# A change to a kernel

A Trainium2 kernel in raw Bass. Each change is traced through the code before it is run; then its result is given, and at the end why.

## The inputs

From the reference program:

~~~python
D_MODEL = 1024
BATCH = 1
SEQ = 256
DEPTH = 1
NSA_HEADS = 8
NSA_KV_GROUPS = 2
NSA_HEADS_PER_GROUP = NSA_HEADS // NSA_KV_GROUPS
NSA_HEAD_DIM = 64
CMP_BLOCK = 32
CMP_STRIDE = 16
CMP_RATIO = CMP_BLOCK // CMP_STRIDE
CMP_HIDDEN = 256
SLC_BLOCK = 64
SLC_TOPK = 16
WINDOW = 512
Q_BLOCK = 128
GLA_HEADS = 4
GLA_KEY_DIM = 64
GLA_VAL_DIM = 128
GLA_RANK = 16
GLA_TAU = 16.0
GLA_CHUNK = 64
MOE_GROUPS = 4
MOE_EXPERTS_PER_GROUP = 8
MOE_N_EXPERTS = MOE_GROUPS * MOE_EXPERTS_PER_GROUP
MOE_TOPK = 2
MOE_D_FF = 512
ROPE_THETA = 10000.0
EPS = 1e-6
NEG_INF = -1e30
FORCED_SCORE = 1e4
NSA_Q_W = NSA_HEADS * NSA_HEAD_DIM
NSA_KV_W = NSA_KV_GROUPS * NSA_HEAD_DIM
GLA_QK_W = GLA_HEADS * GLA_KEY_DIM
GLA_V_W = GLA_HEADS * GLA_VAL_DIM
IN_SPLITS = (NSA_Q_W,) + (NSA_KV_W,) * 6 + (3 * NSA_HEADS, GLA_QK_W, GLA_QK_W, GLA_V_W, GLA_RANK, GLA_V_W, D_MODEL, D_MODEL)
IN_WIDTH = sum(IN_SPLITS)
DEPTH_2 = 2
GRID_W = 64
CTX_LEN = 256
NORM_EPS = 1e-6
HEAD_DIM = 64
A_HEADS = 8
def setup_inputs(seed=0):
    out = dict(first_inputs(seed))
    for name, value in second_inputs(seed + 1).items():
        if name != "x":
            out[name + "_2"] = value
    return out
def setup_inputs(seed=0):
    import zlib
    import numpy as np
    out = dict(_drawn_inputs(seed))
    spreads = {}
    factors = {'cmp_pos_k': 8.0,
     'cmp_b1_k': 8.0,
     'cmp_b2_k': 8.0,
     'cmp_pos_v': 3.959,
     'cmp_b1_v': 8.0,
     'cmp_b2_v': 5.321,
     'gla_norm_g': 3.635,
     'b_grp': 3.368,
     'b_exp': 6.514,
     'g_final': 2.736,
     'ada_b_2': 7.038,
     'norm_g_2': 8.0,
     'a_sink_2': 8.0,
     'b_q_norm_g_2': 8.0,
     'b_w_uq_2': 4.258,
     'b_kv_norm_g_2': 8.0,
     'c_rpb_2': 8.0}
    for name, (base, spread) in spreads.items():
        noise = np.random.default_rng([zlib.crc32(name.encode()), seed]).standard_normal(out[name].shape)
        drawn = base * np.exp(spread * noise) if base else spread * noise
        out[name] = __import__('jax').numpy.asarray(drawn.astype(out[name].dtype))
    for name, factor in factors.items():
        out[name] = (out[name] * factor).astype(out[name].dtype)
    return out
~~~

## The kernel

This version passes the check below. Parts that the changes do not touch are left out, as marked.

~~~python
from collections import namedtuple
from contextlib import ExitStack
import numpy as np
import concourse.bass as bass
from concourse import mybir
from concourse.alu_op_type import AluOpType as ALU
F32 = mybir.dt.float32
F32R = mybir.dt.float32r
I32 = mybir.dt.int32
U32 = mybir.dt.uint32
ACT = mybir.ActivationFunctionType
X = mybir.AxisListType.X
# ... lines 13 to 15 left out
GROUP = 4
# ... lines 17 to 27 left out
Tile = namedtuple("Tile", "v src full n slot")
# ... lines 29 to 41 left out
        self.ps, self.full, self.evac = ps, full, evac
# ... lines 43 to 92 left out
def rows_at(v, n):
    if isinstance(v, tuple):
# ... lines 95 to 107 left out
class Weights:
    def __init__(self, views, sems, source, over):
        self.views, self.sems, self.source, self.over = views, sems, source, over
        self.ring, self.side = None, ""
        self.fours, self.context = None, None
        self.n = [0] * len(views)
        self.tiles, self.order, self.last, self.ahead_of, self.fresh = {}, [], {}, {}, {}
        self.done, self.ends = {}, {}
    def take(self, name):
        ring = self.fours if name[0] in "GUD" else self.context if self.context and name.startswith("ctx/") else self.ring
        key, src, i = (self.side, name), self.source[name.split("/")[-1]], ring.next()
        if isinstance(self.views[i], tuple):
            self.n[i] += 16 * len(self.views[i])
            v, s, at = [], [], 0
            for y in self.views[i]:
                x = y.shape[1] // src.shape[2]
                v.append(shaped(y, (src.shape[0], x, src.shape[2])))
                s.append(src[:, at:at + x, :])
                at += x
            self.tiles[key] = Tile(tuple(v), tuple(s), self.sems[i], self.n[i], i)
        else:
            self.n[i] += 16
            self.tiles[key] = Tile(shaped(self.views[i], src.shape), src, self.sems[i], self.n[i], i)
# ... lines 131 to 153 left out
def build(nc, d, out):
    with ExitStack() as ctx:
        sems = {}
        def sem(name):
            if name not in sems:
                sems[name] = ctx.enter_context(nc.semaphore(name))
            return sems[name]
        def sb(name, shape, dt=F32):
            return ctx.enter_context(nc.sbuf_tensor(name, shape, dt))
        ps = [ctx.enter_context(nc.psum_tensor(f"ps{i}", [128, 512], F32)) for i in range(8)]
# ... lines 164 to 184 left out
        class Region:
            def __init__(self, lo, hi):
                self.at, self.hi = lo, hi
            def __call__(self, name, shape, dt=F32):
# ... lines 189 to 191 left out
                with ExitStack() as s:
                    if self.at:
                        s.enter_context(nc.sbuf_tensor(f"under_{name}", [128, self.at], F32))
# ... lines 195 to 306 left out
        grows = grow[:, :, :].rearrange("p i (m n) -> p i m n", m=2)
        xsm = xs[:, :, :].rearrange("p i (m n) -> p i m n", m=2)
        Q, E, go = la, tmp, q
        rsrow, gateT = cum[:, 0, :], tmp[0:56, 0, :]
        hsum = bT[:, 0, :]
        vcd, cmpT = yn[0:120, 0, :], yn[0:120, 1, 0:256].rearrange("p (i t) -> p i t", i=2)
        ynT, ogT = qT, kT
        grown = bP[:, 0:2, :].rearrange("p a n -> p (a n)")
        kd = [bS[:, i, 0:256].rearrange("p (g a r) -> p g a r", g=2, a=2) for i in range(2)]
        rows = cq[:, :, :].rearrange("p i n -> p (i n)")[:, 0:768].rearrange("p (i h r) -> p i h r", i=2, h=4)
        nsink = rs
        ZT1 = xs[:, :, :].rearrange("p i n -> p (i n)").rearrange("p (k t) -> p k t", k=8)
        A_, V_, G_ = (Steps(None, sem(f"{n}_step")) for n in ("act", "dve", "pool"))
        source = {"sm": d["w_sm"]}
        def quarters(name, src):
            for c in range(4):
                source[f"{name}.{c}"] = src[:, 2 * c:2 * c + 2, :]
        def square(name, w, rows="(p k) n -> p k n"):
            w = w.rearrange(rows, k=8)
            for c in range(2):
                quarters(f"{name}{c}", w[:, :, 512 * c:512 * c + 512])
        for n in ("gqk", "gv", "q", "kv", "gr", "cq", "kva", "qa", "za", "zb"):
            quarters(n, d["w_" + n])
        for x in range(2):
            for c in range(2):
                quarters(f"m{x}{c}", d["w_m"][2 * x + c])
        square("out", d["w_out"])
        square("bo", d["ab_out_w"], "(k p) n -> p k n")
        square("co", d["c_out_w"], "(k p) n -> p k n")
        for j in range(8):
            quarters(f"c{j}", d["w_c"][j])
        for c in range(4):
            if c < 2:
                source[f"kvc.{c}"] = d["w_kvc"][:, 4 * c:4 * c + 4, :]
            source[f"w1k.{c}"] = d["w1k"][:, 4 * c:4 * c + 4, :]
            source[f"w1v.{c}"] = d["w1v"][:, 4 * c:4 * c + 4, :]
            for x in range(2):
                source[f"bias{c}.{x}"] = d["bias"][c // 2][:, 4 * (c % 2) + 2 * x:4 * (c % 2) + 2 * x + 2, :]
        for l in range(2):
            for c in range(6):
                quarters(f"ada{l}{c}", d["w_ada"][l, c])
        for n, rows_ in (("nsa", "(k p) n -> p k n"), ("gla", "(p k) n -> p k n")):
            for c in range(2):
                for x in range(2):
                    source[f"p{n}{c}.{x}"] = d["w_proj_" + n].rearrange(rows_, k=4)[:, 2 * x:2 * x + 2, c * 512:c * 512 + 512]
        for k in range(3):
            source[f"uq.{k}"] = d["b_w_uq"].rearrange("(p k) n -> p k n", k=3)[:, k:k + 1, :]
        for k in range(2):
            source[f"ukv.{k}"] = d["b_w_ukv"].rearrange("(p k) n -> p k n", k=2)[:, k:k + 1, :]
        for x in range(32):
            y, a = x // GROUP, x % GROUP
# ... lines 358 to 364 stand in the diff
        lev0, amask0 = const_o["lev"][0], const_o["amask"][0]
        ring += [rt[:, :, :].rearrange("p a b -> p (a b)"), cst[:, lev0:lev0 + SLOT], cst[:, amask0:amask0 + SLOT]]
        EXTRA, EXTRA_FOUR = (28, 29, 30, 31), 32
        CONTEXT, FOURS, ONCE_FOURS = (12, 19, 20, 21), (EXTRA_FOUR, 13, 14, 15), (16, 17, 18, 33, 35)
        EARLY_FOURS = (17, 18)
        TWO_HALVES, GROW, PIECES = 33, 34, 35
        w_full = [sem(f"w{i}") for i in range(len(ring))]
        OTHER = {22 + x: 13 + x for x in range(6)}
        over = {13: (0, 1, 2, 3), 14: (4, 5, 6, 7), 15: (8, 9, 10, 11)}
        over.update({22 + x: (2 + x,) for x in range(6)})
        extra = [Region(EXTRA_AT + x * SLOT, EXTRA_AT + 4 * SLOT)(f"w_{EXTRA[x]}", [128, SLOT]) for x in range(4)]
        extra.append(Region(EXTRA_AT, EXTRA_AT + 4 * SLOT)(f"w_{EXTRA_FOUR}", [128, 4 * SLOT]))
        over[EXTRA_FOUR] = EXTRA
        extra.append((grow[:, :, :].rearrange("p i n -> p (i n)"), bSPT[:, 3:7, :].rearrange("p i n -> p (i n)")))
        extra.append(growc)
        extra.append((vT[:, 4:8, :].rearrange("p k t -> p (k t)"), junk, *(places_[:, i, 16:32, :].rearrange("p e j -> p (e j)") for i in range(2)),
                      ckc[:, :, :].rearrange("p i n -> p (i n)"), cqc[:, :, :].rearrange("p i n -> p (i n)")[:, 0:512]))
        W = Weights([x if isinstance(x, tuple) else x[:, :] for x in ring + ring[2:8] + extra], w_full + w_full[13:19] + [sem(f"w{x}") for x in (*EXTRA, EXTRA_FOUR, TWO_HALVES, GROW, PIECES)], source, over)
        W.ring = Ring(*EXTRA[1:], *range(10), EXTRA[0])
        class Split:
            def __init__(self, tag, ab):
                self.names, self.on_pool, self.ab = [], [], ab
                self.whole = sem(f"{tag}_whole")
                self.parts = [sem(f"{tag}_parts{i}") for i in range(NAB)]
                self.used = sem(f"{tag}_used")
                self.n_used = 0
                self.done = {}
                self.at = {}
            def add(self, name, on_pool=False):
                if name not in self.names:
                    self.names.append(name)
                    self.on_pool.append(on_pool)
                    W[name]
                return self.names.index(name)
            def a(self, j):
                return shaped(self.ab[:, j % NAB, 0, :], W[self.names[j]].v.shape)
            def b(self, j):
                return shaped(self.ab[:, j % NAB, 1, :], W[self.names[j]].v.shape)
            def ready(self, e, j):
                e.wait_ge(self.parts[j % NAB], j // NAB + 1)
            def gone(self, j, ins):
                ins.then_inc(self.used, 1)
                self.n_used += 1
                self.done[j] = (self.used, self.n_used)
        S1, S2 = Split("s1", ab0), Split("s2", ab1)
        def act_splits(e, sp, name, more=0):
            upto = min(sp.names.index(name) + 1 + more, len(sp.names))
            for j in range(sp.at.get("act", 0), upto):
                w = W[sp.names[j]]
                if j >= NAB:
                    e.wait_ge(*sp.done[j - NAB])
# ... lines 416 to 477 left out
        def mm(e, out_, pairs, start=True, stop=True):
            for i, (l, r) in enumerate(pairs):
                ins = e.matmul(out_, l, r, start=start and i == 0, stop=stop and i == len(pairs) - 1)
            return ins
# ... lines 482 to 562 left out
        def pe_attend(e, at, ring_, need):
# ... lines 564 to 566 left out
            for step in range(at.n + 4):
# ... lines 568 to 588 left out
                if 0 <= i < at.n:
# ... lines 590 to 593 left out
                    mm(e, t.ps[:, 0:64], [(at.T[:, i % 3, j * 128:(j + 1) * 128], v) for j, v in enumerate(u["v"])]).then_inc(t.full, 1)
        def dve_attend(e, at, steps, bias_ready=None):
            for step in range(at.n + 4):
                yield
                i = step - 1 + at.soon
                if 0 <= i < at.n:
# ... lines 600 to 607 left out
                    elif u["mode"] == "biased":
# ... lines 609 to 621 left out
                    elif u["mode"] == "biased":
# ... lines 623 to 635 left out
        def act_attend(e, at):
            for step in range(at.n + 4):
                yield
                i = step - 1 + at.soon
                if 0 <= i < at.n:
# ... lines 641 to 649 left out
                    else:
                        src = at.S[:, i % 2, 0:nk] if u["mode"] == "masked" else t.ps[:, 0:nk]
                        ins = e.activation(p[:, 0:nk], src, ACT.Exp, bias=m[:, 1:2], scale=sc, accum_out=m[:, 2:3])
                        if u["mode"] == "plain":
                            ins.then_inc(t.evac, 1)
                        elif not at.sink:
# ... lines 656 to 799 left out
        def act_pairs(e, at, more=None):
            for step in range(at.n + 1):
                if step < at.n:
                    m = st[:, step % 4, :]
                    for hp in range(2):
# ... lines 805 to 810 left out
                        src = bS[:, hp, :] if at.masked else t.ps[:, :]
                        ins = e.activation(bP[:, u % 3, :], src, ACT.Exp, bias=m[:, hp:hp + 1], scale=-1.0, accum_out=m[:, 2 + hp:3 + hp])
# ... lines 813 to 961 left out
        def pe_decayed(e, ring):
# ... lines 963 to 995 left out
            for i in range(2):
                t = bank.take(ring, "gla_o")
                free(e, t)
                for hh in range(4):
# ... lines 1000 to 1003 left out
                    ins = mm(e, t.ps[:, v], pairs)
# ... lines 1005 to 1235 left out
        def pe_first(e):
# ... lines 1237 to 1332 left out
            for m in range(2):
# ... lines 1334 to 1338 left out
                for g in range(2):
                    ins = mm(e, t.ps[0:15, g * 64:g * 64 + 64], [(hid[:, m, c, 15 * g:15 * g + 15], w2[:, c, :]) for c in range(2)])
# ... lines 1341 to 1553 left out
        def dve_first(e):
# ... lines 1555 to 1598 left out
            for m, t in enumerate(bank["kvc"]):
# ... lines 1600 to 1606 left out
                for g in range(2):
                    for jp in range(2):
                        p0 = 64 * jp
                        src = bS[p0:p0 + 64, g ^ jp, 0:256].rearrange("p (n s) -> p s n", s=16)
                        for half in range(2):
                            ins = e.tensor_tensor(Bt[p0:p0 + 64, m, 8 * half:8 * half + 8, 15 * g:15 * g + 15], src[:, jp:16:2, half:half + 15],
# ... lines 1613 to 2207 left out
        GROUPS = 32 // GROUP
# ... lines 2209 to 2216 left out
        def pe_route(e, steps):
# ... lines 2218 to 2220 left out
            for i in range(2):
# ... lines 2222 to 2225 left out
                mm(e, t.ps[:, 0:128], [(vT[:, k, i * 128:(i + 1) * 128], wr[k]) for k in range(8)]).then_inc(t.full, 1)
# ... lines 2227 to 2230 left out
            mm(e, t.ps[:, 0:32], [(C("before"), A[:, 0, :])])
            mm(e, t.ps[:, 32:64], [(C("ones"), A[:, 0, :]), (C("before"), A[:, 1, :])])
            mm(e, t.ps[:, 64:96], [(C("ones"), A[:, 0, :]), (C("ones"), A[:, 1, :])]).then_inc(t.full, 1)
# ... lines 2234 to 2269 left out
                chain(e.tensor_tensor(oh, x, top.to_broadcast([128, 2, n]), ALU.is_equal))
                chain(e.tensor_tensor(oh, oh, bc(C("desc")[:, 8 - n:8], 1, 2), ALU.mult))
                chain(e.tensor_reduce(dn[:, :, 0], oh, X, ALU.max))
                chain(e.tensor_tensor(oh, oh, dn.to_broadcast([128, 2, n]), ALU.is_equal))
            chain(e.tensor_reduce(m1[:, :, 0], g4, X, ALU.max))
            e.tensor_tensor(eg, g4, m1.to_broadcast([128, 2, 4]), ALU.subtract).then_inc(lowered, 1)
            first_max(oh4, g4, m1, 4)
            groups = tb_.rearrange("p i (g e) -> p i g e", g=4)
            for i in range(2):
                V_.did(e.tensor_tensor(groups[:, i], e32[:, i], bc(oh4[:, i], 2, 8), ALU.mult))
            V_.after()
            for i in range(2):
                V_.did(e.tensor_reduce(in8[:, i], groups[:, i].rearrange("p g e -> p e g"), X, ALU.add))
            V_.after()
            chain(e.tensor_reduce(ma[:, :, 0], in8, X, ALU.max))
            first_max(oh8, in8, ma, 8)
            chain(e.scalar_tensor_tensor(out=t8, in0=oh8, scalar=NEG, in1=in8, op0=ALU.mult, op1=ALU.add))
            chain(e.tensor_reduce(mb[:, :, 0], t8, X, ALU.max))
            first_max(oh8b, t8, mb, 8)
            e.tensor_tensor(e2, mb, ma, ALU.subtract).then_inc(lowered, 1)
            chain(e.tensor_tensor(t8, oh8, oh8b, ALU.add))
            av = A.rearrange("p i (g e) -> p i g e", g=4)
            e.tensor_tensor(av[:, 0], bc(t8[:, 0], 1, 4), bc(oh4[:, 0], 2, 8), ALU.mult)
            e.tensor_tensor(av[:, 1], bc(t8[:, 1], 1, 4), bc(oh4[:, 1], 2, 8), ALU.mult).then_inc(routing, 1)
            e.wait_ge(route_exp, GROUP_TOP)
            V_.did(e.tensor_reduce(sg[:, :, 0], eg, X, ALU.add))
            e.wait_ge(route_exp, SECOND_TOP)
            chain(e.tensor_scalar(dn, e2, 1.0, None, ALU.add))
            chain(e.tensor_tensor(dn, dn, sg, ALU.mult))
            chain(e.reciprocal(c1, dn))
            chain(e.tensor_tensor(c2, c1, e2, ALU.mult))
            chain(e.tensor_tensor(oh8, oh8, c1.to_broadcast([128, 2, 8]), ALU.mult))
            chain(e.tensor_tensor(oh8b, oh8b, c2.to_broadcast([128, 2, 8]), ALU.mult))
            chain(e.tensor_tensor(oh8, oh8, oh8b, ALU.add))
            cv = comb[:, :, :].rearrange("p i (g e) -> p i g e", g=4)
            e.tensor_tensor(cv[:, 0], bc(oh8[:, 0], 1, 4), bc(oh4[:, 0], 2, 8), ALU.mult)
            e.tensor_tensor(cv[:, 1], bc(oh8[:, 1], 1, 4), bc(oh4[:, 1], 2, 8), ALU.mult).then_inc(routing, 1)
            t = bank["count"][0]
            e.wait_ge(t.full, t.n)
            e.wait_ge(routing, ONEHOT)
            V_.did(e.tensor_reduce(cnt[:, :], t.ps[:, 64:96], X, ALU.max))
            e.scalar_tensor_tensor(out=key[:, :, :], in0=t.ps[:, 0:64].rearrange("p (i e) -> p i e", i=2), scalar=1.0, in1=A,
                                   op0=ALU.add, op1=ALU.mult).then_inc(t.evac, 1)
            V_.after()
            e.tensor_copy(flag[:, :], cnt[0:1, :]).then_inc(routing, 1)
            e.wait_ge(t.evac, t.n)
            dve_places(e, 0)
            some(steps, 4)
        def dve_places(e, x):
            for i in range(2):
                ins = e.tensor_tensor(places_[:, i, x:x + 8, :], bc(C("iota")[:, 0:CAP], 1, 8), bc(key[:, i, x:x + 8], 2, CAP), ALU.is_equal)
# ... lines 2321 to 2326 stand in the diff
            if at <= CTX_LAST:
                return CTX_NORM2 * (at - CTX_FROM) / (CTX_LAST - CTX_FROM)
            return CTX_NORM2 + (CTX_WORK - CTX_NORM2) * (at - CTX_LAST) / (CTX_POINTS - CTX_LAST)
        def pe_sparse(e, steps):
            pace = Pace(steps)
            def gather(p, parts=(0, 4)):
                for k0 in parts:
                    t = sbank.take(MOE, "gather")
                    free(e, t)
                    e.wait_ge(placed, p * GROUP // 8 + 1)
                    e.wait_ge(scaled_h, 2)
                    for k in range(4):
                        ins = mm(e, t.ps[:, k * 128:(k + 1) * 128],
                                 [(xs[:, i, (k0 + k) * 128:(k0 + k + 1) * 128],
                                   places_[:, i, GROUP * p:GROUP * p + GROUP, :].rearrange("p e j -> p (e j)")) for i in range(2)])
                    ins.then_inc(t.full, 1)
            def up(p, n):
                t = sbank.take(MOE, n)
                free(e, t)
                for c in range(4):
                    name = f"{n.upper()}{p}.{c}"
                    if n == "g" and c % 2 == 0:
                        x = sbank["gather"][2 * p + c // 2]
                        e.wait_ge(x.evac, x.n)
                    w = W[name]
                    e.wait_ge(w.full, w.n)
                    for k in range(2):
                        for a in range(GROUP):
                            o = slice(CAP * a, CAP * a + CAP)
                            ins = e.matmul(t.ps[o, :], ve[:, p % 2, 2 * c + k, o], rows_at(w.v, 2 * a + k), start=c + k == 0, stop=c + k == 4)
                    if c < 3:
                        ins.then_inc(up_used, 1)
                        W.release(name, up_used, 6 * p + 3 * (n == "u") + c + 1)
                    else:
                        ins.then_inc(t.full, 1)
                        W.release(name, t.full, t.n)
                    pace.go()
            def put_back(p):
                for x in sbank["weights"][p:p + 1] + sbank["y"][2 * p:2 * p + 2]:
                    e.wait_ge(x.evac, x.n)
                if p == GROUPS - 1:
                    for b in range(4):
                        e.wait_ge(bank.evac[b], bank.n[b])
                    for x in sbank["put"][-4:]:
                        e.wait_ge(x.evac, x.n)
                for i in range(2):
                    for c in range(2):
                        if p < GROUPS - 1:
                            t = sbank.take(MOE, "put")
                            free(e, t)
                            to, done = t.ps, t.full
                        else:
                            to, done = ps[2 * i + c], summed
                        e.matmul(to[:, :], sw[:, p % 2, i * 128:(i + 1) * 128], yk[:, p % 2, c * 512:c * 512 + 512],
                                 start=True, stop=True).then_inc(done, 1)
            def weights(p):
                t = sbank.take(MOE, "weights")
                free(e, t)
                e.wait_ge(weighed, p + 1)
                for i in range(2):
                    ins = e.transpose(t.ps[:, i * 128:(i + 1) * 128], gwt[:, p % 2, i].rearrange("p e j -> p (e j)"), ident)
                ins.then_inc(t.full, 1)
            def down(p):
                x = sbank["turn"][p]
                e.wait_ge(x.evac, x.n)
# ... lines 2392 to 2407 stand in the diff
                        ins.then_inc(down_used, 1)
                        W.release(f"D{p}.{f}", down_used, 3 * p + f + 1)
                    else:
                        W.release(f"D{p}.{f}", t.full, t.n)
                    if p + f == 0:
                        pe_last_quarter(e, "cq", 416)
                    pace.go()
            def pe_idle_last(e, n):
                b = MOE.banks[MOE.at % len(MOE.banks)]
                t = Use(ps[b], sbank.full[b], sbank.evac[b], sbank.n[b] + 1)
                free(e, t)
                pe_idle(e, t, n, LEV)
            def turn(p):
                t, x = sbank.take(MOE, "turn"), sbank["u"][p]
                free(e, t)
                e.wait_ge(x.evac, x.n)
                for f in range(4):
                    ins = e.transpose(t.ps[:, f * 128:(f + 1) * 128], hp_[p % 2][:, f * 128:(f + 1) * 128], ident)
                ins.then_inc(t.full, 1)
            gather(0)
            for p in range(GROUPS):
                up(p, "g")
                if p > 0:
                    put_back(p - 1)
                up(p, "u")
                weights(p)
                if p < GROUPS - 1:
                    gather(p + 1, (0,))
                turn(p)
                if p < GROUPS - 1:
                    gather(p + 1, (4,))
                down(p)
            pace.rest()
            put_back(GROUPS - 1)
        def act_sparse(e, steps):
            pace = Pace(steps)
            for p in range(GROUPS):
                for _ in range(4):
                    pace.follow()
                t = sbank["g"][p]
                e.wait_ge(t.full, t.n)
                if p > 0:
                    x = sbank["u"][p - 1]
                    e.wait_ge(x.evac, x.n)
                e.activation(sl, t.ps[:, :], ACT.Silu).then_inc(t.evac, 1)
                for _ in range(4):
                    pace.follow()
                t = sbank["turn"][p]
                e.wait_ge(t.full, t.n)
                if p >= 2:
                    x = sbank["y"][2 * (p - 2) + 1]
# ... lines 2459 to 2472 left out
        def dve_sparse(e, steps):
# ... lines 2474 to 2495 left out
            for p in range(GROUPS):
# ... lines 2497 to 2518 left out
                if p < GROUPS - 1:
                    gathered(p + 1)
                for _ in range(4):
                    pace.follow()
            pace.rest()
        def pool_sparse(e, steps):
            pace = Pace(steps)
            e.wait_ge(routing, COMBINED)
            for p in range(GROUPS):
                e.wait_ge(placed, p * GROUP // 8 + 1)
                if p >= 2:
                    x = sbank["weights"][p - 2]
                    e.wait_ge(x.full, x.n)
                e.tensor_tensor(gwt[:, p % 2], places_[:, :, GROUP * p:GROUP * p + GROUP, :],
                                bc(comb[:, :, GROUP * p:GROUP * p + GROUP], 3, CAP), ALU.mult).then_inc(weighed, 1)
                for _ in range(12):
                    pace.follow()
            pace.rest()
        dbank = Banks(ps, [None] * 4 + [sem(f"moe_full{i}") for i in range(4)], [None] * 4 + [sem(f"moe_evac{i}") for i in range(4)])
        DENSE = Ring(4, 5, 6, 7)
        d_silu, d_h, d_down = sem("many_silu"), sem("many_h"), sem("many_down")
        combT = bP[0:32, 0, 0:256]
        cb = bP[:, 1, :].rearrange("p (a t) -> p a t", a=2)
        dsl = bP[:, 2, :].rearrange("p (a t) -> p a t", a=2)
        dhT = places_[:, :, :, :].rearrange("p i e j -> p (i e j)").rearrange("p (a f t) -> p a f t", a=2, f=4)
        def pe_dense(e, steps):
            def up(x):
                t = dbank.take(DENSE, "cb")
                free(e, t)
                if x == 0:
                    g = dbank["combT"][0]
                    e.wait_ge(g.evac, g.n)
                e.matmul(t.ps[:, 0:256], ident[0:32, x:x + 1].to_broadcast([32, 128]), combT, start=True, stop=True).then_inc(t.full, 1)
                for c in range(4):
                    for n in "gu":
                        W[f"{n}{x}.{c}"]
                for f in range(4):
                    t = dbank.take(DENSE, "f")
                    free(e, t)
                    for n, o in (("g", 0), ("u", 256)):
                        for k in range(8):
                            w = W[f"{n}{x}.{k // 2}"]
                            if f == 0 and k % 2 == 0:
                                e.wait_ge(w.full, w.n)
                            ins = e.matmul(t.ps[:, o:o + 256], w.v[:, k % 2, f * 128:(f + 1) * 128], vT[:, k, :], start=k == 0, stop=k == 7)
                    ins.then_inc(t.full, 1)
                for c in range(4):
                    for n in "gu":
                        W.release(f"{n}{x}.{c}", t.full, t.n)
            def down(x):
                e.wait_ge(d_h, 4 * x + 4)
                for f in range(4):
                    w = W[f"d{x}.{f}"]
# ... lines 2572 to 2578 stand in the diff
                if x < 31:
                    ins.then_inc(d_down, 1)
                for f in range(4):
                    W.release(f"d{x}.{f}", *((d_down, x + 1) if x < 31 else (summed, 4)))
            for k in ahead:
                if W.tiles[k].slot in (*ONCE_FOURS, GROW):
                    e.wait_ge(W.tiles[k].full, W.tiles[k].n)
            pe_last_quarter(e, "cq", 416)
            e.wait_ge(scaled_h, 2)
            for i in range(2):
                for k0 in (0, 4):
                    t = dbank.take(DENSE, "rows")
                    free(e, t)
                    for k in range(4):
                        ins = e.transpose(t.ps[:, k * 128:(k + 1) * 128], turned_rows(i)[:, k0 + k, :], ident)
                    ins.then_inc(t.full, 1)
            for t in dbank["rows"]:
                e.wait_ge(t.evac, t.n)
            Pace(steps).rest()
            for b in range(4):
                e.wait_ge(bank.evac[b], bank.n[b])
            t = dbank.take(DENSE, "combT")
            e.wait_ge(routing, COMBINED)
            for i in range(2):
                ins = e.transpose(t.ps[0:32, i * 128:(i + 1) * 128], comb[:, i, :], ident)
            ins.then_inc(t.full, 1)
            for x in range(32):
                up(x)
                down(x)
        def act_dense(e, steps):
            act_evac(e, "ctx/cq", [cqc[:, i, :] for i in range(2)])
            Pace(steps).rest()
            t = dbank["combT"][0]
            e.wait_ge(t.full, t.n)
            e.activation(combT, t.ps[0:32, 0:256], ACT.Copy).then_inc(t.evac, 1)
            for x in range(32):
                t = dbank["cb"][x]
                e.wait_ge(t.full, t.n)
                if x >= 2:
                    e.wait_ge(d_h, 4 * x - 4)
                e.activation(cb[:, x % 2, :], t.ps[:, 0:256], ACT.Copy).then_inc(t.evac, 1)
                for f in range(4):
                    n, t = 4 * x + f, dbank["f"][4 * x + f]
                    e.wait_ge(t.full, t.n)
                    if n >= 2:
                        e.wait_ge(d_h, n - 1)
                    e.activation(dsl[:, f % 2, :], t.ps[:, 0:256], ACT.Silu).then_inc(d_silu, 1)
        def dve_dense(e, steps):
            for n, t in enumerate(dbank["rows"]):
                i, k0 = n // 2, n % 2 * 4
                e.wait_ge(t.full, t.n)
# ... lines 2630 to 2632 left out
            for x in range(32):
# ... lines 2634 to 2637 left out
                for f in range(4):
                    t, o = dbank["f"][4 * x + f], dhT[:, x % 2, f, :]
# ... lines 2640 to 2800 left out
        last_half, last_sq = sem("last_half"), sem("last_sq")
        def act_last_squares(e, c):
            for i in range(2):
                o = slice(c * 512, c * 512 + 512)
                if c == 0:
                    e.wait_ge(last_half, i + 1)
# ... lines 2807 to 2890 left out
        def dve_residual(e, name, c, n0):
            for i in range(2):
                t, o = bank[name][i], h[:, i, c * 512:c * 512 + 512]
                V_.after()
                if n0 == 2 and 0 < 2 * c + i < 3:
                    e.wait_ge(last_half, 2 * c + i)
# ... lines 2897 to 2904 left out
                elif n0 == 2:
                    ins.then_inc(last_half, 1)
# ... lines 2907 to 2915 left out
        def dve_second(e):
# ... lines 2917 to 3045 left out
            for c in range(2):
                dve_lin(e, S2, f"co{c}")
                dve_residual(e, f"co{c}", c, 2)
                if c == 0:
                    all_emptied(e, "grown1")
                    e.wait_ge(last_half, 2)
# ... lines 3052 to 3077 left out
            def lower_bo1(step):
                if step == 3:
                    rest_splits(e, "pool", S2, "bo0.1")
            pool_pairs(e, LAT, lower_bo1)
            e.wait_ge(*use("lat_s"))
            for c in range(2):
                out_lower(e, ZT, c, c + 1, o_lower)
            rest_splits(e, "pool", S2, "bo1.3")
            pool_rsqrt(e, 0, 2, (res_sq, 2))
            for i in range(2):
                pool_norm(e, i, UA, UB)
            e.wait_ge(lower, 12)
            e.memset(Bm[:, :, 256:512], 0.0).then_inc(bias_zero, 1)
            e.wait_ge(bias_zero, 1)
            def bias(p):
                j, i = p // 2, p % 2
                name = f"bias{j // 2}.{j % 2}"
                w = W[name]
                e.wait_ge(w.full, w.n)
                if p >= 2:
                    e.wait_ge(*NEAR.top(2 * p - 3))
                e.tensor_tensor(Bm[:, 2 * i:2 * i + 2, 0:256].rearrange("p h (r k) -> p h r k", k=64), bc(bc(C("colmask"), 1, 4), 1, 2),
                                w.v[:, :, 256 * i:256 * i + 256].rearrange("p h (r k) -> p h r k", k=64), ALU.subtract).then_inc(bias_set, 1)
                W.release(name, bias_set, 2 * j + 2)
            def ahead_one(step):
                if step == 0:
                    bias(0)
                if step < 15:
                    bias(step + 1)
                if step in (8, 12):
                    out_lower(e, ZT1, (step - 8) // 4, 5 + (step - 8) // 4, o_lower)
            pool_pairs(e, NEAR, ahead_one)
            out_lower(e, ZT1, 2, 7, o_lower)
            for i in range(2):
                e.wait_ge(last_sq, 3 + i)
                G_.did(e.tensor_scalar(ss[:, i:i + 1], ss[:, i:i + 1], ss[:, 2 + i:3 + i], EPS, ALU.add, ALU.add))
                G_.after()
                e.tensor_tensor(rs[:, i:i + 1], ss[:, i:i + 1], nhalf[:, 0:1], ALU.pow).then_inc(rooted, 1)
        def fetch(e, k):
            side, name = k
            w = W.tiles[k]
            for q in W.ahead_of[k]:
                e.wait_ge(*(W.done.get((side, q[1])) or W.done["", q[1]]))
            if w.slot in EARLY_FOURS:
                e.wait_ge(*use("ogT"))
            elif w.slot in (*CONTEXT, GROW) and W.fresh[k]:
                e.wait_ge(*W.done["", "pgla1.1"])
            elif w.slot == TWO_HALVES:
                e.wait_ge(*use("mxT"))
            elif w.slot == PIECES:
                e.wait_ge(*use("router"))
# ... lines 3129 to 3135 stand in the diff
                e.dma_start(w.v, w.src).then_inc(w.full, 16)
        def sp_first(e):
            e.dma_start(cst[:, 0:first_n], d["const"][:, 0:first_n]).then_inc(load_x, 16)
            e.dma_start(h[:, 0:2, :], d["x"].rearrange("o (t p) d -> p (o t) d", p=128)).then_inc(load_x, 16)
            e.dma_start(sml[:, 0:first_s], d["small"][:, 0:first_s]).then_inc(load0, 16)
            e.dma_start(post[:, :], d["pos"]).then_inc(load0, 16)
            for k in W.order[0:9]:
                fetch(e, k)
            e.dma_start(cst[:, first_n:amask0], d["const"][:, first_n:amask0]).then_inc(load1, 16)
            e.dma_start(sml[:, first_s:], d["small"][:, first_s:]).then_inc(load1, 16)
            e.dma_start(h[:, 2:4, :], d["ctx"].rearrange("o (t p) d -> p (o t) d", p=128)).then_inc(load1, 16)
            soon = [k for k in ahead if W.tiles[k].slot in EARLY_FOURS]
            for k in W.order[9:n_first]:
                if k[1] == "pgla1.0":
                    for q in soon:
                        fetch(e, q)
                fetch(e, k)
            by_slot = {W.tiles[k].slot: k for k in ahead}
            for x in (*FOURS[0:2], TWO_HALVES, FOURS[2], 16, PIECES, FOURS[3], GROW):
                fetch(e, by_slot[x])
        def sp_experts(e, side):
            for k in W.order:
                if k[0] == side and k not in ahead:
                    fetch(e, k)
            for k in second[0:8]:
                p = W.ends[side][W.tiles[k].slot]
                w = W.tiles[k]
                e.wait_ge(*(W.done.get((side, p[1])) or W.done["", p[1]]))
                e.dma_start(w.v, w.src).then_inc(w.full, 16)
            p = W.ends[side][CONTEXT[3]]
            e.wait_ge(*(W.done.get((side, p[1])) or W.done["", p[1]]))
            e.dma_start(cst[:, amask0:], d["const"][:, amask0:]).then_inc(load1, 16)
        def sp_second(e):
            for k in second[8:]:
                fetch(e, k)
            for i in range(2):
                e.wait_ge(out_ready, i + 1)
                e.dma_start(out.rearrange("o (t p) d -> p (o t) d", p=128)[:, i, :], xs[:, i, :]).then_inc(s_out, 16)
            e.wait_ge(s_out, 32)
        def counts():
            return (list(bank.n), {n: list(v) for n, v in bank.named.items()}, halves.n, A_.n, V_.n, G_.n, [r.at for r in (ALL, FOUR, MOE)])
        def back_to(c):
            bank.n, bank.named, halves.n, A_.n, V_.n, G_.n = list(c[0]), {n: list(v) for n, v in c[1].items()}, *c[2:6]
            for r, at in zip((ALL, FOUR, MOE), c[6]):
                r.at = at
        def experts(e, few, many, planned=False):
            e.wait_ge(routing, FLAGGED)
            v = e.value_load(flag[:, :])
            c = counts()
            with e.If(v < CAP + 1):
                W.enter("few")
# ... lines 3187 to 3218 left out
        def _(e):
# ... lines 3220 to 3223 left out
            W.fours = Fours(FOURS, (*FOURS[0:3], PIECES, 17, 18, 16, TWO_HALVES, FOURS[3]))
# ... lines 3225 to 3258 left out
def constants():
# ... lines 3260 to 3299 left out
    return np.concatenate([np.asarray(o[n], f).reshape(128, w) for n, w in CONST], 1)
def tiles(w, k, *cols):
    w = w.reshape(128, k, w.shape[1])
    return np.ascontiguousarray(np.concatenate([w[:, :, c] for c in cols], 2))
def kernel(**inputs):
# ... lines 3305 to 3314 left out
    def kmaj(v, k):
        return v.reshape(128, k)
    def tmaj(v, k):
        return v.reshape(k, 128).T
    def rep(v):
        return np.broadcast_to(v.reshape(1, -1), (128, v.size))
    def pairs(pos):
        return pos.reshape(16, 128).T
    def half(s, n):
        return slice(s.start + n * 64, s.start + n * 64 + 64)
    wr = np.concatenate([a["w_grp"][0], a["w_exp"][0]], 1).reshape(128, 288)
    wa2 = np.zeros((128, 256), f)
    wa2[0:16] = a["gla_w_a2"][0]
    small = {
        "gmix": kmaj(a["g_mix"][0], 8), "gffn": kmaj(a["g_ffn"][0], 8), "gfin": kmaj(a["g_final"], 8),
        "ng0": kmaj(a["norm_g_2"][0], 8), "ng1": kmaj(a["norm_g_2"][1], 8), "fin2": kmaj(a["final_g_2"], 8),
        "qng": kmaj(a["b_q_norm_g_2"][0], 3), "kvng": kmaj(a["b_kv_norm_g_2"][0], 2),
        "glang": kmaj(a["gla_norm_g"][0], 4), "b1k": tmaj(a["cmp_b1_k"][0], 2), "b1v": tmaj(a["cmp_b1_v"][0], 2),
        "glaba": tmaj(a["gla_b_a"][0], 2),
        "cc": np.stack([kmaj(a["c_2"][0], 8), kmaj(a["c_ctx_2"], 8)], 2).reshape(128, 16),
        "adab": a["ada_b_2"].reshape(2, 3, 128, 8).transpose(2, 0, 1, 3).reshape(128, 48),
        "posk": pairs(a["cmp_pos_k"][0]), "posv": pairs(a["cmp_pos_v"][0]),
        "w2k": a["cmp_w2_k"][0].reshape(2, 128, 64).transpose(1, 0, 2).reshape(128, 128),
        "w2v": a["cmp_w2_v"][0].reshape(2, 128, 64).transpose(1, 0, 2).reshape(128, 128),
        "wr": wr, "wa2": wa2, "b2k": rep(a["cmp_b2_k"][0]), "b2v": rep(a["cmp_b2_v"][0]),
        "brout": np.concatenate([rep(a["b_grp"][0]), rep(a["b_exp"][0])], 1), "sink": rep(a["a_sink_2"][0]),
    }
    pos = a["positions"][0]
    ends = np.zeros(128, np.int64)
    ends[0:15] = 16 * np.arange(15) + 31
    t = np.arange(256)
    dr = t[None, :] // 64 - t[:, None] // 64 + 7
    dc = np.clip(t[None, :] % 64 - t[:, None] % 64 + 15, 0, 30)
    bias = a["c_rpb_2"][0][:, dr, dc].reshape(2, 8, 2, 128, 256).transpose(0, 3, 1, 2, 4).reshape(2, 128, 8, 512)
    def pos_tile(w):
        return np.ascontiguousarray(w.reshape(16, 128, 256).transpose(1, 0, 2))
    def by_fours(w):
        return w.reshape(8, 4, 128, 4, 2, 512).transpose(0, 3, 2, 1, 4, 5).reshape(8, 4, 128, 8, 512)
    ada = a["ada_w_2"].reshape(2, 128, 8, 3, 128, 8).transpose(0, 3, 5, 1, 2, 4)
    ada = ada.reshape(2, 6, 4, 128, 8, 128).transpose(0, 1, 3, 4, 2, 5).reshape(2, 6, 128, 8, 512)
    send = {
        "const": constants(),
        "small": np.concatenate([np.asarray(small[n]).reshape(128, w) for n, w in SMALL], 1),
        "pos": np.stack([pos[0:128], pos[128:256], pos[ends]], 1),
        "x": a["x"], "ctx": a["ctx_2"],
        "w_gqk": tiles(w_in, 8, col[8], col[9]), "w_sm": tiles(np.concatenate([w_in, np.zeros((1024, 16), f)], 1), 8, col[11], slice(c[15], c[15] + 16), col[7]),
        "w_gv": tiles(w_in, 8, col[10]), "w_q": tiles(w_in, 8, col[0]),
        "w_kv": tiles(w_in, 8, col[3], col[5], col[4], col[6]),
        "w_kvc": tiles(w_in, 8, *[half(col[m], g) for m in (1, 2) for g in range(2)]),
        "w1k": pos_tile(a["cmp_w1_k"][0]), "w1v": pos_tile(a["cmp_w1_v"][0]),
        "w_gr": tiles(w_in, 8, col[12]),
# ... lines 3366 to 3372 stand in the diff
        "w_za": tiles(ab, 8, slice(768, 1280)), "w_zb": tiles(ab, 8, slice(1952, 2464)),
        "w_cq": tiles(ab, 8, slice(1280, 1664), slice(1920, 1952)),
        "b_w_uq": a["b_w_uq_2"][0], "b_w_ukv": a["b_w_ukv_2"][0], "ab_out_w": a["ab_out_w_2"][0],
        "w_c": np.stack([tiles(cin, 8, slice(512 * j, 512 * j + 512)) for j in range(8)]),
        "bias": np.ascontiguousarray(bias), "c_out_w": a["c_out_w_2"][0],
    }
    nc = _bacc.Bacc("TRN2", target_bir_lowering=False, num_devices=1, dynamic_dma_scratch_size=64)
    arrays, d = {}, {}
    for name, v in send.items():
        v = np.ascontiguousarray(v)
        arrays[f"in_{name}"] = v
        d[name] = nc.dram_tensor(f"in_{name}", v.shape, _mybir.dt.from_np(v.dtype), kind="ExternalInput").ap()
    out = nc.dram_tensor("out_0", (1, 256, 1024), _mybir.dt.float32, kind="ExternalOutput").ap()
    build(nc, d, out)
    r = _run(nc, [arrays], core_ids=[0])
    return r.results[0]["out_0"]
~~~

## The check

Each version is built for the chip and then run in the instruction-level simulator with its race detector on. The run must end, and the outputs must be finite and agree with the reference within bounds. A version can fail by a data race, a semaphore race, a deadlock, NaN or inf, wrong values, a read of memory that it has not written, or a refusal by the build. The simulator fills memory that was never written with NaN and refuses most reads of bytes that still belong to an earlier tile. The race detector takes semaphore waits and drains, with what follows from them, as order. Queue order serves between TensorE's matmuls and transposes, except in the row-tile case below; on another engine it does not order a compute instruction's write after an earlier compute instruction's read, whatever the distance. It also counts as data races, when nothing orders them, two engines on one PSUM bank and 32-partition quadrant, reads included; two matmuls from different row tiles of one tiling mode into one bank and quadrant; and two Pool instructions in which different Q7 cores both read or both write the same 16 partitions, the cores being counted from each operand's start partition. A wait on an engine's compute instruction covers its earlier compute instructions. Most reads of SBUF or PSUM bytes last written under another tensor's name are refused, padding included.

## Change 1, to the kernel above

~~~diff
--- before.py
+++ after.py
@@ -358,7 +358,7 @@
             for c in range(4):
                 source[f"g{x}.{c}"] = d["w_gate"][y, c][:, 2 * a:2 * a + 2, :]
                 source[f"u{x}.{c}"] = d["w_up"][y, c][:, 2 * a:2 * a + 2, :]
-                source[f"d{x}.{c}"] = d["w_down"][y, c][:, a:a + 1, :]
+                source[f"d{x}.{c}"] = d["w_down"][y, c].rearrange("p (h b) (t n) -> p h (b t) n", h=2, t=2)[:, :, a, :]
         for y in range(32 // GROUP):
             for c in range(4):
                 source[f"G{y}.{c}"], source[f"U{y}.{c}"], source[f"D{y}.{c}"] = (d["w_" + n][y, c] for n in ("gate", "up", "down"))
@@ -2321,6 +2321,8 @@
             ins.then_inc(placed, 1)
         sbank = Banks(ps, [None] * 4 + [sem(f"moe_full{i}") for i in range(4)], [None] * 4 + [sem(f"moe_evac{i}") for i in range(4)])
         up_used, down_used = sem("up_used"), sem("down_used")
+        LAST_DOWN = f"D{GROUPS - 1}.3"
+        last_half, LAST_HALF = W.sems[TWO_HALVES], 16 * len(W.views[TWO_HALVES]) + 16
         weighed = sem("weighed")
         CTX_WORK, CTX_POINTS, CTX_FROM, CTX_LAST, CTX_NORM2 = 1901, 94, 8, 81, 1552
         def ctx_target(at):
@@ -2392,16 +2394,19 @@
                 use_ = [sbank.take(MOE, "y") for _ in range(2)]
                 for f in range(4):
                     w = W[f"D{p}.{f}"]
-                    if p == GROUPS - 1 and f > 0:
-                        pe_idle_last(e, 5)
+                    if p == GROUPS - 1 and f == 2:
+                        pe_idle_last(e, 4)
                     e.wait_ge(w.full, w.n)
                     for c, t in enumerate(use_):
                         if f == 0:
                             free(e, t)
+                        if f"D{p}.{f}" == LAST_DOWN and c == 1:
+                            pe_idle_last(e, 2)
+                            e.wait_ge(last_half, LAST_HALF)
                         for a in range(GROUP):
                             o = slice(CAP * a, CAP * a + CAP)
                             ins = e.matmul(t.ps[o, :], hT[:, p % 2, f * 128 + CAP * a:f * 128 + CAP * a + CAP],
-                                           w.v[:, a, c * 512:c * 512 + 512], start=f == 0, stop=f == 3)
+                                           w.v[:, 2 * c + a // 2, a % 2 * 512:a % 2 * 512 + 512], start=f == 0, stop=f == 3)
                         if f == 3:
                             ins.then_inc(t.full, 1)
                     if f < 3:
@@ -2572,7 +2577,7 @@
                     e.wait_ge(w.full, w.n)
                 for i in range(2):
                     for c in range(2):
-                        ins = mm(e, ps[2 * i + c][:, :], [(dhT[:, x % 2, f, i * 128:(i + 1) * 128], W[f"d{x}.{f}"].v[:, 0, c * 512:c * 512 + 512])
+                        ins = mm(e, ps[2 * i + c][:, :], [(dhT[:, x % 2, f, i * 128:(i + 1) * 128], W[f"d{x}.{f}"].v[:, c, :])
                                                           for f in range(4)], start=x == 0, stop=x == 31)
                         if x == 31:
                             ins.then_inc(summed, 1)
@@ -3129,7 +3134,10 @@
                 e.wait_ge(scaled_h, 2)
             elif [x for x in W.fresh[k] if x >= 10 and x not in EXTRA]:
                 e.wait_ge(*use("out1"))
-            if isinstance(w.v, tuple):
+            if name == LAST_DOWN:
+                e.dma_start(w.v[:, 0:2, :], w.src[:, 0:2, :]).then_inc(w.full, 16)
+                e.dma_start(w.v[:, 2:4, :], w.src[:, 2:4, :]).then_inc(last_half, 16)
+            elif isinstance(w.v, tuple):
                 for v, src in zip(w.v, w.src):
                     e.dma_start(v, src).then_inc(w.full, 16)
             else:
@@ -3366,7 +3374,7 @@
         "w_m": np.stack([tiles(w_in, 8, slice(c[13] + 512 * j, c[13] + 512 * j + 512)) for j in range(4)]),
         "w_proj_nsa": a["w_proj_nsa"][0], "w_proj_gla": a["w_proj_gla"][0], "w_out": a["w_out"][0],
         "w_gate": by_fours(a["w_gate"][0]), "w_up": by_fours(a["w_up"][0]),
-        "w_down": a["w_down"][0].reshape(8, 4, 4, 128, 1024).transpose(0, 2, 3, 1, 4),
+        "w_down": a["w_down"][0].reshape(8, 4, 4, 128, 2, 512).transpose(0, 2, 3, 4, 1, 5).reshape(8, 4, 128, 4, 1024),
         "w_ada": np.ascontiguousarray(ada),
         "w_qa": tiles(ab, 8, slice(0, 512)),
         "w_kva": tiles(ab, 8, slice(512, 768), slice(1664, 1920)),
~~~

### Trace

1. The diff, in order.
- Hunk 1: the sources `d{x}.{c}` of the dense path become shape (128, 2, 512), taken from a regrouped `w_down`.
- Hunk 2: adds `LAST_DOWN = f"D{GROUPS - 1}.3"`, and binds `last_half, LAST_HALF` to `W.sems[TWO_HALVES]` and a count.
- Hunk 3: `down` in `pe_sparse` gets new idle placement, a wait `e.wait_ge(last_half, LAST_HALF)` before c == 1 of the last weight, and a new index into `w.v`.
- Hunk 4: the dense `down` reads `v[:, c, :]`.
- Hunk 5: `fetch` splits the DMA of `LAST_DOWN` in two, on `w.full` and on `last_half`.
- Hunk 6: the host layout of `w_down`.

2. Host layout. The reshape gives (8 y, 4 a, 4 f, 128 p, 2 c, 512 n). The transpose (0,2,3,4,1,5) gives (y, f, p, c, a, n), and the last three axes are 4096 wide, stored as (4, 1024). Element (c, a, n) is at c·2048 + a·512 + n, so row 2c + a//2 and column (a%2)·512 + n. The sparse operand `w.v[:, 2 * c + a // 2, a % 2 * 512:a % 2 * 512 + 512]` agrees: c=0,a=0 gives row 0, column 0; c=0,a=3 gives row 1, column 512; c=1,a=2 gives row 3, column 0. The values match.

3. Dense source. `"p (h b) (t n) -> p h (b t) n"` with h=2, t=2 has strides h 2048, b 1024, t 512. (b t) merges with stride 512 and equals a. Indexing a leaves (128, 2, 512), which is 1024 floats per partition as before. `shaped(self.views[i], src.shape)` lays it as h·512 + n, and `v[:, c, :]` reads 512 columns of half c. This closes. Lower-case names do not match `name[0] in "GUD"`, so they go to the plain ring and not to the tuple views.

4. Does the slot of D7.3 allow `w.v[:, 0:2, :]`? A tuple would fail there. `down` already indexed `w.v[:, a, ...]` for every D, so D tiles have plain views. Each half moves 2·1024 floats per partition. c == 0 reads rows 0 and 1, the first half, and c == 1 reads rows 2 and 3, the second. The split suits the reads.

5. The semaphore the author intended. `W.sems` is `w_full` (22) + `w_full[13:19]` (6) + 8 = 36 entries, so index 33 is TWO_HALVES. `self.views[33]` has two pieces, so `LAST_HALF` = 32 + 16 = 48. After the single fill of slot 33 the semaphore `w33` is at 32, and the second half of D7.3 would take it to 48. As intended, the count fits.

6. Which object does `last_half` name when the code runs? Hunk 2's binding stands at the body level of `build`. Later in the same body stands the unchanged line `last_half, last_sq = sem("last_half"), sem("last_sq")`. `down` is nested in `pe_sparse`, and `fetch` is nested in `build`; neither assigns `last_half`, so both read it from the enclosing `build` scope at call time. `fetch` is defined after the second binding. `pe_sparse` is defined before it, but a Python closure holds the variable, not its value.

7. When is `pe_sparse` called? The engine bodies follow `experts`, as `def _(e)` near the end of `build`, and the branch that enters "few" is inside `experts`, defined after `sp_second`. Both are well after the second binding. `pe_sparse` needs the flag branch and `e.wait_ge(routing, FLAGGED)`, so no earlier call is plausible. At emission `last_half` is therefore `sem("last_half")`, while `LAST_HALF` was bound only once and stays 48.

8. Who increments `sem("last_half")` before the wait? In `fetch`, the second half of D7.3 adds 16. The other increments are in `dve_residual` under `elif n0 == 2: ins.then_inc(last_half, 1)`, called for `co0` and `co1` in `dve_second`. That phase comes after the experts and is fed by PE results.

9. Run by hand. p = 7, f = 0: `w.full` arrives and the matmuls go to both y banks. f = 1: the same. f = 2: idle, then matmuls. f = 3: `w.full` rises by 16 from the first half and c = 0 runs four matmuls. Then c == 1: `pe_idle_last(e, 2)` and a wait for `last_half` >= 48. The semaphore reads 16 once the DMA has landed. Nothing else adds to it: DVE's few increments need the co products, which stand behind this wait on the TensorE queue. By the Trainium skill's page on DMA, a completed DMA with this increment contributes 16 in all, so 16 is the ceiling here. PE never proceeds.

10. Effects downstream. `ins.then_inc(t.full, 1)` for c == 1 of y is never issued, so `put_back(7)`, which waits on y's evac, and `summed` are never reached. ACT, DVE and SP stop behind them. The later waits `e.wait_ge(last_half, i + 1)` would also have been met too early by the 16, a second fault on values or order in the second phase, but it lies behind the hang.

11. Is the sparse branch taken? `e.If(v < CAP + 1)` chooses it when no expert has more than CAP tokens. CAP is 32, from GROUP·CAP = 128 rows, against a mean of 16 tokens per expert (256·2/32). The bias factors on `b_grp` and `b_exp` could skew that, and the printed lines do not settle the count. On the dense side `fetch` never sees D7.3, `last_half` is untouched and steps 2 and 3 show right layouts, so that side would pass. The care spent on pacing the sparse path suggests it is the one that runs.

12. Idle placement. `pe_idle_last` targets the next bank in MOE and first frees it. It now falls between c = 0 and c = 1 of f = 3, while both y groups are open, but those are in other banks, since `sbank.take(MOE, "y")` advanced the ring past both. No `first_mm` there clears a y bank.

13. Weighing. The layouts and the split are sound. The rebinding of `last_half` makes the wait for 48 meet a semaphore that can reach only 16, on every schedule of the sparse branch. The early-met waits of the second phase come later. The forecast is a hang of TensorE in the last `down`, with the dense branch being taken as the only way past.

Verdict before the run: it deadlocks (chance of passing: 7 in 100).

### Result

The version deadlocked.

~~~text
DeadlockException: Deadlock detected!
simulate(): machine quiescent with 37 timeline(s) still parked — deadlock:
  core 0 I-11045: parked on SemWait { wait: SyncWait { sync_type: semaphore, id: 229, ant_name: Some("moe_full3"), wait_mode: sem_ge_imm, wait_value: Some(23), wait_reg: None }, receive_overhead_ns: 4 }
  core 0 I-14646: parked on SemWait { wait: SyncWait { sync_type: semaphore, id: 223, ant_name: Some("summed"), wait_mode: sem_ge_imm, wait_value: Some(1), wait_reg: None }, receive_overhead_ns: 7 }
  core 0 I-15912: parked on SemWait { wait: SyncWait { sync_type: semaphore, id: 252, ant_name: Some("mean_ready"), wait_mode: sem_ge_imm, wait_value: Some(1), wait_reg: None }, receive_overhead_ns: 35 }
[cut]
~~~

## Trying a fix

Steps 6 to 10 found this fault. Of the 92 `sbank` takes, y's c == 1 is the last, likely `moe_full3`'s 23rd; `summed` 1 awaits `put_back(7)`, and `mean_ready` is likely downstream. The message is cut before any `last_half` line. The change's semaphore needs its own name.

~~~diff
--- before.py
+++ after.py
@@ -2323,5 +2323,5 @@
         up_used, down_used = sem("up_used"), sem("down_used")
         LAST_DOWN = f"D{GROUPS - 1}.3"
-        last_half, LAST_HALF = W.sems[TWO_HALVES], 16 * len(W.views[TWO_HALVES]) + 16
+        down_half, DOWN_HALF = W.sems[TWO_HALVES], 16 * len(W.views[TWO_HALVES]) + 16
         weighed = sem("weighed")
         CTX_WORK, CTX_POINTS, CTX_FROM, CTX_LAST, CTX_NORM2 = 1901, 94, 8, 81, 1552
@@ -2403,5 +2403,5 @@
                         if f"D{p}.{f}" == LAST_DOWN and c == 1:
                             pe_idle_last(e, 2)
-                            e.wait_ge(last_half, LAST_HALF)
+                            e.wait_ge(down_half, DOWN_HALF)
                         for a in range(GROUP):
                             o = slice(CAP * a, CAP * a + CAP)
@@ -3137,5 +3137,5 @@
             if name == LAST_DOWN:
                 e.dma_start(w.v[:, 0:2, :], w.src[:, 0:2, :]).then_inc(w.full, 16)
-                e.dma_start(w.v[:, 2:4, :], w.src[:, 2:4, :]).then_inc(last_half, 16)
+                e.dma_start(w.v[:, 2:4, :], w.src[:, 2:4, :]).then_inc(down_half, 16)
             elif isinstance(w.v, tuple):
                 for v, src in zip(w.v, w.src):
~~~

The fetch and the wait now share slot 33's semaphore: 32 from its single two-piece fill, then 16, gives 48. `dve_residual` regains `last_half` from zero. The new increment follows the release of the last weight's slot, likely after the wait for 32, so no semaphore race is expected. The remaining risk is a second filling of slot 33 or a fault in the moved idle matmuls, whose bank is neither y bank. A pass is likely. Chance of passing: 90 in 100.

The patched version passed the check.

The run confirms that 32 + 16 meets the wait for 48 and that the moved idle matmuls do no harm; the patched version was not run on a chip. The patch cures the fault and gives up nothing: the split DMA, the new layout and the idle placement stay. The dense hunks build, but this input takes the sparse branch, so their values are not proven. No other place needs mending.

## Why change 1 failed

The deciding rule is Python's late lookup of enclosing variables, read from the code: a nested function called after a second binding sees that binding, while a name bound once keeps its value. With it goes the Trainium skill's DMA page, giving 16 per completed DMA. Before the change, `last_half` had one binding in `build`, which protected its users. A chip would hang too (not run), since the count is unreachable there as well.

The trace in hindsight. The forecast was right, by the real cause. Steps 6 to 9 decided it, and they hold: the rebinding, then 16 against 48. The result settles the doubt of step 11: the sparse branch is taken. That CAP is 32 was inferred there, and the single fill of slot 33 in step 5 leaned partly on left-out lines; the patched version's pass with a wait for 48 supports the latter. Step 12 took the size of the MOE ring on trust. It is also wrong that both y groups are open between c = 0 and c = 1 of f = 3: the c = 0 matmuls there carry `stop=f == 3` and have already raised `t.full`, so only the c = 1 group is open. Both are open at the other idle point, before f = 2, which the step leaves out; its conclusion, that the idle matmuls clear neither y bank, does not depend on this. The second fault of step 10, 16 extra on `last_half` meeting the later `last_half` waits early, was not reached in the failing run and is absent from the patched version, where `last_half` again belongs to the second phase alone.

To carry over. When a change adds a name in a long enclosing function whose nested functions run later, search the whole body for another binding of it, then recount each wait on the object that the last binding gives.
